# A change to a kernel

A Trainium2 kernel in Tile. Each change is traced through the code before it is run; then its result is given, and at the end why.

## The inputs

From the reference program:

~~~python
D_MODEL = 1024
BATCH = 1
SEQ = 512
DEPTH = 2
CTX_LEN = 256
GRID_W = 64
EPS = 1e-6
BRANCH_W = 512
N_BRANCH = 3
CONV_K = 4
DK_A = 128
H_A = BRANCH_W // DK_A
W_A = H_A * DK_A
CHUNK = 64
W_B = BRANCH_W
NB_B = 8
BW_B = W_B // NB_B
RGLRU_C = 8.0
DH_C = 128
H_C = BRANCH_W // DH_C
W_C = H_C * DH_C
WIN_R = 8
WIN_C = 16
QCB = 16
KCB = 32
ROPE_BASE = 10000.0
SPLIT_SIZES = (3 * W_A, W_A, 2 * H_A, 2 * H_A, W_B, W_B, 3 * W_C, W_C, N_BRANCH * D_MODEL)
N_IN = sum(SPLIT_SIZES)
kernel_name = "hybrid_gdn_rglru_natten_prefix_trunk"
_drawn_inputs = setup_inputs
def setup_inputs(seed: int = 0) -> dict:
    key = jax.random.key(seed)
    ks = jax.random.split(key, 24)
    f32 = jnp.float32
    def nrm(k, shape, s):
        return jax.random.normal(k, shape, f32) * s
    dt = jnp.exp(jax.random.uniform(ks[11], (DEPTH, 2, H_A), f32, math.log(1e-3), math.log(1e-1)))
    lam_a = jax.random.uniform(ks[19], (DEPTH, 2, W_B), f32, 0.9, 0.999) ** (1.0 / RGLRU_C)
    return {
        "x": nrm(ks[0], (BATCH, SEQ, D_MODEL), 1.0),
        "c": nrm(ks[1], (BATCH, D_MODEL), 1.0),
        "ctx": nrm(ks[2], (BATCH, CTX_LEN, D_MODEL), 1.0),
        "c_ctx": nrm(ks[3], (D_MODEL,), 1.0),
        "w_mod": nrm(ks[4], (DEPTH, D_MODEL, 3 * D_MODEL), 0.5 * D_MODEL ** -0.5),
        "b_mod": nrm(ks[5], (DEPTH, 3 * D_MODEL), 0.02),
        "g_pre": 1.0 + nrm(ks[6], (DEPTH, D_MODEL), 0.02),
        "g_post": 1.0 + nrm(ks[7], (DEPTH, D_MODEL), 0.02),
        "w_in": nrm(ks[8], (DEPTH, D_MODEL, N_IN), D_MODEL ** -0.5),
        "conv_a": nrm(ks[9], (DEPTH, CONV_K, 3 * W_A), CONV_K ** -0.5),
        "a_log": jnp.log(jax.random.uniform(ks[10], (DEPTH, 2, H_A), f32, 1.0, 16.0)),
        "dt_bias": dt + jnp.log(-jnp.expm1(-dt)),
        "onorm_a": 1.0 + nrm(ks[12], (DEPTH, DK_A), 0.02),
        "conv_b": nrm(ks[13], (DEPTH, CONV_K, W_B), CONV_K ** -0.5),
        "conv_b_bias": nrm(ks[14], (DEPTH, W_B), 0.02),
        "lru_wa": nrm(ks[15], (DEPTH, 2, NB_B, BW_B, BW_B), BW_B ** -0.5),
        "lru_ba": nrm(ks[16], (DEPTH, 2, W_B), 0.02),
        "lru_wx": nrm(ks[17], (DEPTH, 2, NB_B, BW_B, BW_B), BW_B ** -0.5),
        "lru_bx": nrm(ks[18], (DEPTH, 2, W_B), 0.02),
        "lru_lam": jnp.log(lam_a) - jnp.log1p(-lam_a),
        "rpb": nrm(ks[20], (DEPTH, H_C, 2 * WIN_R - 1, 2 * WIN_C - 1), 0.02),
        "w_branch": nrm(ks[21], (DEPTH, N_BRANCH, BRANCH_W, D_MODEL), BRANCH_W ** -0.5),
        "w_out": nrm(ks[22], (DEPTH, D_MODEL, D_MODEL), D_MODEL ** -0.5),
    }
def setup_inputs(seed=0):
    import zlib
    import numpy as np
    out = dict(_drawn_inputs(seed))
    spreads = {}
    factors = {'g_pre': 5.693,
     'g_post': 6.897,
     'a_log': 2.768,
     'onorm_a': 8.0,
     'lru_ba': 8.0,
     'lru_bx': 8.0,
     'rpb': 34.112}
    for name, (base, spread) in spreads.items():
        noise = np.random.default_rng([zlib.crc32(name.encode()), seed]).standard_normal(out[name].shape)
        drawn = base * np.exp(spread * noise) if base else spread * noise
        out[name] = __import__('jax').numpy.asarray(drawn.astype(out[name].dtype))
    for name, factor in factors.items():
        out[name] = (out[name] * factor).astype(out[name].dtype)
    return out
~~~

## The kernel

This version passes the check below. Parts that the changes do not touch are left out, as marked.

~~~python
import math
from contextlib import ExitStack
import numpy as np
import concourse.bass as bass
import concourse.tile as tile
from concourse import mybir
F32 = mybir.dt.float32
F16 = mybir.dt.float16
F32R = mybir.dt.float32r
I32 = mybir.dt.int32
AF = mybir.ActivationFunctionType
OP = mybir.AluOpType
PSUM = bass.MemoryType.PSUM
P = 128
D = 1024
KD = D // P
SEQ = 512
CTX = 256
NT = SEQ + CTX
LT = SEQ // P
TT = NT // P
DEPTH = 2
EPS = 1e-6
NH = 4
GAP = 2
FETCH = 2.0
ORDERED = {mybir.EngineType.PE, mybir.EngineType.DVE, mybir.EngineType.Activation, mybir.EngineType.Pool}
LAT = 0.2
SLACK = -0.2
FINE = ("k", "q", "v", "g")
SH = 16.0
SW = 128.0
UN = 1.0 / (SH * SW)
ORDER_F = (4, 5, 0, 1, 2, 3)
ORDER_R = (5, 4, 3, 2, 1, 0)
NEG = -1.0e30
RGLRU_C = 8.0
ATT = 1.0 / math.sqrt(128.0)
class Task:
    def __init__(self, gen, rank, at):
        self.gen, self.rank, self.at, self.gate, self.done = gen, rank, at, None, False
class Flow:
    def __init__(self):
        self.now, self.tasks = 0.0, []
        self.free, self.ready, self.used, self.near = {}, {}, {}, {}
        self.banks, self.kept, self.wire, self.ring = [None] * 5, set(), 0.0, []
        self.spent, self.touch, self.sp, self.pool = set(), {}, 0.0, []
    def spawn(self, gen, rank, delay=0.0):
        t = Task(gen, rank, self.now + delay)
        self.tasks.append(t)
        return t
# ... lines 52 to 96 left out
        end = self.free[eng] = start + us
        self.last = (start, us)
        if eng == "pool" and us > 0.25:
            self.pool = self.pool[-20:] + [(start, end)]
        for x in ins:
            self.used[x.name] = max(self.used.get(x.name, 0.0), end)
            if x.space == PSUM:
                self.touch[x.name] = (eng, end)
        for x in (aps[0], kw.get("accum_out")):
            if x is not None:
                self.ready[x.name] = end + LAT
                self.near[x.name] = eng
    def sooner(self, n, src):
        r = self.ready.get(src.name, 0.0)
        return (max(self.free.get("dve", 0.0), r) + n / 960.0 + 0.07
                < max(self.free.get("act", 0.0), r) + n / 1200.0 + 0.09)
    def fetched(self, dst, ring=False):
        at = max(self.now, self.sp)
        if ring:
            i = self.ring.index(dst.name)
            if i > 2:
                at = max(at, self.used.get(self.ring[i - 3], at))
        self.sp = at + 0.06
        self.wire = max(self.wire, at) + 4 * math.prod(dst.shape) / 357e3
        self.ready[dst.name] = self.wire + FETCH
    def slot(self):
        return len(self.ring) < 3 or self.ring[-3] in self.spent
    def freed(self, *names):
        for n in names:
            if n not in self.spent:
                yield lambda: n in self.spent
            yield self.used.get(n, 0.0) - self.now
    def product(self, dst, us):
        self.now += us
        self.ready[dst.name] = self.now + LAT
        self.near[dst.name] = "pe"
    def until(self, *tiles, slack=SLACK):
        return max(self.ready.get(t.name, 0.0) for t in tiles) - self.now - slack
    def bank_free(self, i):
        t = self.banks[i]
        if t is None:
            return 0.0
        return 1e9 if t in self.kept else self.used.get(t, self.now + 1.5)
    def room(self, n=1):
        while True:
            d = sorted(self.bank_free(i) for i in range(len(self.banks)))[n - 1] - self.now
            if d <= 0:
                return
            yield min(d, 1.0)
    def hold(self, tile_, keep):
        i = min(range(len(self.banks)), key=self.bank_free)
        self.banks[i] = tile_.name
        if keep:
            self.kept.add(tile_.name)
    def drop(self, *tiles):
        self.kept.difference_update(t.name for t in tiles)
        self.spent.update(t.name for t in tiles)
class Engine:
    def __init__(self, flow, name, eng):
        self.flow, self.name, self.eng = flow, name, eng
    def __getattr__(self, op):
        real = getattr(self.eng, op)
        def call(*args, **kw):
            self.flow.note(self.name, op, args, kw)
            return real(*args, **kw)
        return call
def ended(*tasks):
    return lambda: all(t.done for t in tasks)
def schedule(l):
    a = lambda hh: [("a", hh, w, u) for w in "kqv" for u in range(2)]
    a0, a1 = a(0), a(1)
    z = [("z", hd) for hd in range(NH)]
    kqv = [[(w, hd) for w in "kqv"] for hd in range(NH)]
    za = [("za", i) for i in range(NH)]
    s = [a0[0], z[0], a0[1], z[1], a0[2], z[2], a0[3], z[3], a0[4], kqv[0][0], a0[5]]
    s += kqv[0][1:] + kqv[1] + kqv[2]
    s += [a1[0], kqv[3][0], a1[1], kqv[3][1], a1[2], kqv[3][2], a1[3], za[0], a1[4], za[1], a1[5], ("merge",)]
    s += [("g", 2, m) for m in range(KD)] + [za[2], za[3], ("lru",)]
    s += [("zb", 0), ("xb", 0), ("xb", 1)]
    for j in range(1, 4):
        s += [("zb", j)] + [("xb", j + 1)] * (j < 3)
    s += [("g", 0, m) for m in range(KD)] + [("out",)] + [("g", 1, m) for m in range(KD)]
    return s
def chunk_of(t):
    if t[0] == "a":
        return {"q": 0, "k": 4, "v": 8}[t[2]] + 2 * t[1] + t[3]
    if t[0] == "g":
        return 40 + 8 * t[1] + t[2]
    return {"za": 12, "xb": 16, "zb": 20, "q": 24, "k": 28, "v": 32, "z": 36}[t[0]] + t[1]
def build(tc, A, out):
    nc = tc.nc
    es = ExitStack()
    fl = Flow()
    V, S, G = (Engine(fl, n, e) for n, e in (("dve", nc.vector), ("act", nc.scalar), ("pool", nc.gpsimd)))
    def pool(name, bufs=1, space=None):
        kw = {"space": space} if space is not None else {}
        return es.enter_context(tc.tile_pool(name=name, bufs=bufs, **kw))
    cons = pool("cons")
    lay = pool("lay", 2)
    wp = pool("wp", 2)
    hp = pool("hp")
    yp = pool("yp", 2)
    small = pool("small", 3)
    plat = pool("plat", 2, PSUM)
    pctx = pool("pctx", 1, PSUM)
    pot = pool("pot", 5, PSUM)
    def copy(dst, src_):
        if fl.sooner(math.prod(src_.shape[1:]), src_):
            V.tensor_copy(dst, src_)
        else:
            S.activation(dst, src_, AF.Copy)
    def mm(dst, lhsT, rhs, **kw):
        n = math.prod(rhs.shape[1:])
        nc.tensor.matmul(dst, lhsT, rhs, **kw)
        fl.product(dst, max(n, 70) * 4 / 2400.0 + 0.02 if rhs.dtype == F32 else max(n / 2400.0 + 0.004, 0.035))
    def tp(dst, src_, idt):
        nc.tensor.transpose(dst, src_, idt)
        fl.product(dst, 0.115 if src_.dtype == F32 else 0.064)
    lats, ctxs = [], []
    def lat_t(name):
        t = plat.tile([P, SEQ], F32, tag="lat", name=name)
        lats.append(t.name)
        return t
    def ctx_t(name):
        t = pctx.tile([P, CTX], F32, tag="ctx", name=name + "c")
        ctxs.append(t.name)
        return t
    def pair_t(name, wide=True):
        return lat_t(name), ctx_t(name) if wide else None
    def pst(name, shape, dt=F32, keep=False):
        t = pot.tile(shape, dt, tag="ot", name=name)
        fl.hold(t, keep)
        return t
    ident = cons.tile([P, P], F32, name="ident")
    cc = cons.tile([P, KD, 2], F32, name="cc")
    sel4 = cons.tile([P, 4], F32, name="sel4")
    def load_first():
        nc.sync.dma_start(ident, A["ident"])
        nc.sync.dma_start(cc, A["cc"])
        nc.sync.dma_start(sel4, A["sel4"])
    ident16 = cons.tile([P, P], F16, name="ident16")
    C = {}
    def raw_t(shape, name):
        t = wp.tile(shape, F32, tag="raw", name=name, bufs=3)
        fl.ring.append(t.name)
        return t
    def load_consts():
        for name, shape, dt in (("cos", [P, LT, P], F32), ("sin", [P, LT, P], F32), ("lm", [P, 2, 2, P], F16),
                                ("lmc", [P, 5, 2, 64], F16), ("bd", [P, P], F16)):
            C[name] = cons.tile(shape, dt, name=name)
            nc.sync.dma_start(C[name], A[name])
        t = raw_t([P, 5, P], "tri")
        nc.sync.dma_start(t, A["tri"])
        C["tri"] = cons.tile([P, 5, P], F32R, name="trir")
        return t
    def put_consts(t):
        V.tensor_copy(C["tri"], t)
        fl.drop(t)
        C["cum"], C["sgt"], C["ones"] = C["tri"][:, 0:2], C["tri"][:, 2:4], C["tri"][:, 4]
    def const_t(name, shape, v, dt=F32):
        t = cons.tile(shape, dt, name=name)
        V.memset(t, v)
        return t
# ... lines 260 to 262 left out
    def rsqrt(dst, v, n, tag):
        yg = small.tile([P, 2, n], F32, tag=tag + "y", name=tag + "y")
        t = small.tile([P, n], F32, tag=tag + "t", name=tag + "t")
        V.scalar_tensor_tensor(yg[:, 0].bitcast(I32), v.bitcast(I32), -0.5, magic.to_broadcast([P, n]),
                               op0=OP.mult, op1=OP.add)
        V.scalar_tensor_tensor(yg[:, 1], v, 0.5, yg[:, 0], op0=OP.mult, op1=OP.mult)
        for it in range(3):
            V.tensor_tensor(t, yg[:, 0], yg[:, 1], OP.mult)
            if it == 2:
                V.scalar_tensor_tensor(dst, t, -1.5, yg[:, 0], op0=OP.add, op1=OP.mult)
            else:
                V.scalar_tensor_tensor(yg, t[:, None, :].to_broadcast([P, 2, n]), -1.5, yg, op0=OP.add, op1=OP.mult)
    def softplus(dst, z, n, tag):
        w = small.tile([P, n], F32, tag=tag + "w", name=tag + "w", bufs=1)
        s = small.tile([P, n], F32, tag=tag + "s", name=tag + "s", bufs=1)
        q = small.tile([P, n], F32, tag=tag + "q", name=tag + "q", bufs=1)
        p = small.tile([P, n], F32, tag=tag + "p", name=tag + "p", bufs=1)
# ... lines 280 to 293 left out
    class Weights:
        def __init__(self):
            self.seq, self.raw, self.pair, self.more, self.n = [], [], [], None, 0
            for l in range(DEPTH):
                for t in schedule(l):
                    if len(t) > 1:
                        self.seq.append((A["w_in"][l, chunk_of(t)], KD, (l,) + t))
                    if t[0] == "g":
                        self.seq.append((A["w_branch"][l, t[1], t[2]], 4, (l, "b") + t[1:]))
        def load(self):
            if self.seq:
                src_, nk, key = self.seq.pop(0)
                raw = raw_t([P, nk, P], "raw")
                nc.sync.dma_start(raw, src_)
                fl.fetched(raw, True)
                self.raw.append((raw, nk, key))
        def split(self, pool_=None):
            if self.raw:
# ... lines 312 to 320 left out
                hi = (pool_ or wp).tile([P, nk, P], F16, tag="whi", name=f"whi_{key[1]}", **kw)
                lo = (pool_ or wp).tile([P, nk, P], F16, tag="wlo", name=f"wlo_{key[1]}", **kw)
# ... lines 323 to 333 left out
        def take(self, key):
            yield lambda: self.pair and self.pair[0][3]
            hi, lo, k, _ = self.pair.pop(0)
            assert k == key, (k, key)
            yield fl.until(hi)
            return hi, lo
        def ahead(self):
            def loads():
                yield fl.slot
                self.load()
            fl.spawn(loads(), 0)
            fl.spawn(self.split(), 7, 0.3)
        def widen(self, pool_):
            self.more = pool_
            if pool_ is not None:
                self.ahead()
    W = Weights()
    def seg(dst, off, w, ks, nk, xs, a, b, ahead=False):
        hi, lo = w
        for k in ks:
            for part in range(2):
                mm(dst[:, a - off:b - off], hi[:, k, :], xs(part, k, a, b), start=(k == 0 and part == 0), stop=False)
                yield 0.0
            if ahead and k == 0:
                W.ahead()
        yield fl.until(lo)
        for k in ks:
            mm(dst[:, a - off:b - off], lo[:, k, :], xs(0, k, a, b), start=False, stop=(k == nk - 1))
            yield 0.0
    def proj(nk, xs, wide, nm, key, shared=False):
        w = yield from W.take(key)
        if shared:
            yield from fl.room(1 + wide)
            lat, ctx = pst(nm, [P, SEQ], keep=True), pst(nm + "c", [P, CTX], keep=True) if wide else None
        else:
            yield from fl.freed(*lats[-2:-1])
            lat, ctx = lat_t(nm), None
        yield from seg(lat, 0, w, range(nk), nk, xs, 0, SEQ, True)
        if wide:
            if not shared:
                yield from fl.freed(*ctxs[-1:])
                ctx = ctx_t(nm)
            yield from seg(ctx, SEQ, w, range(nk), nk, xs, SEQ, NT)
        return lat, ctx
    def both(o):
        return [(p, sl) for p, sl in zip(o[::-1], (slice(SEQ, NT), slice(0, SEQ))) if p is not None]
    sc = cons.tile([P, KD, 32], F32, name="sc")
# ... lines 381 to 400 left out
    def mod_tiles(l, out_):
        out_["cond"] = lay.tile([P, KD, 3], F32, tag="cond", name=f"cond{l}")
        nc.sync.dma_start(out_["cond"], A["cond"][l])
        out_["sa"] = lay.tile([P, KD, 2], F32, tag="sa", name=f"sa{l}")
        out_["sb"] = lay.tile([P, KD, 2], F32, tag="sb", name=f"sb{l}")
    def mod_cols(l, out_, row, k0, n):
        pt = pst(f"pmt{l}", [P, n, 2, 2])
        for j in range(n):
            mm(pt[:, j].rearrange("p a b -> p (a b)"), row[:, j * P:(j + 1) * P], sel4, start=True, stop=True)
        ks = slice(k0, k0 + n)
        bias = out_["cond"][:, ks, 0:2].unsqueeze(3).to_broadcast([P, n, 2, 2])
        t = small.tile([P, 4, 2, 2], F32, tag="modt", name="modt", bufs=1)[:, :n]
        V.tensor_tensor(t, pt, bias, OP.add)
        V.tensor_scalar(out_["sb"][:, ks], t[:, :, 0], SH, None, op0=OP.mult)
        V.tensor_scalar(out_["sa"][:, ks], t[:, :, 1], 1.0, SH, op0=OP.add, op1=OP.mult)
        V.tensor_tensor(out_["sa"][:, ks], out_["sa"][:, ks],
                        out_["cond"][:, ks, 2:3].to_broadcast([P, n, 2]), OP.mult)
    def modulation(l, out_, halves, load, rowt):
        def fin(hf):
            def f(pm):
                row = rowt()
                S.activation(row, pm, AF.Copy)
                fl.drop(pm)
                yield
                mod_cols(l, out_, row, 4 * hf, 4)
            return f
        mod_tiles(l, out_)
        for hf in halves:
            yield from mod_rows(l, hf, fin(hf), load)
    def wload(l, part, k):
        raw = raw_t([P, 2, 2, 256], "wm")
        nc.sync.dma_start(raw, A["w_mod"][l, part, k])
        fl.fetched(raw, True)
        return raw
    def gate_rows(l, pp, wp_, out_, rowt):
        row = rowt()
        nc.sync.dma_start(row, A["b_gate"][l])
        def fin(pm):
            V.tensor_tensor(row, pm, row, OP.add)
            fl.drop(pm)
            gg = pp.tile([P, 2, D], F32, name="gg")
# ... lines 442 to 458 left out
        def load(l, part, i):
            t = wp_.tile([P, 2, 2, 256], F32, tag="wm", name="wm", bufs=2)
            nc.sync.dma_start(t, A["w_mod"][l, part, i])
            fl.fetched(t)
            return t
        yield from mod_rows(l, 2, fin, load, 2)
    def tile_rstd(ss, dst, scale, tag):
        v = small.tile([P, 1], F32, tag=tag + "v", name=tag + "v")
        V.scalar_tensor_tensor(v, ss, scale, eps_t, op0=OP.mult, op1=OP.add)
        rsqrt(dst, v, 1, tag)
    def normed(pp, xt, there):
        jk = pp.tile([P, 512], F16, tag="jk", name="jk")
        ss = small.tile([P, 2], F32, tag="nss", name="nss")
# ... lines 472 to 476 left out
        r = small.tile([P, 1], F32, tag="nr", name="nr")
        tile_rstd(ss[:, 0:1], r, 1.0 / D, "n")
        sq = pp.tile([P, D], F32, tag="xo", name="sq", bufs=6)
# ... lines 480 to 482 left out
    def hx(part, k, a, b):
        return st["h"][:, part, k, a:b]
    def startup(mod, firsts):
        with tc.tile_pool(name="n0", bufs=1) as pp:
            xT = pp.tile([P, KD, NT], F32, name="xT")
            h = st["h"] = hp.tile([P, 2, KD, NT], F16, tag="h", name="h0")
            xts, raws = {}, {}
            def fetch_x(ts):
                for t in ts:
                    xts[t] = pp.tile([P, D], F32, tag="xt", name="xt", bufs=TT)
                    nc.sync.dma_start(xts[t], A["xin"][t * P:(t + 1) * P, :])
                    fl.fetched(xts[t])
            def fetch_mod(q):
                for k in range(0, KD, 2):
                    raw = raws[q, k] = pp.tile([P, 2, 2, 256], F32, tag="wm", name="wm", bufs=12)
                    nc.sync.dma_start(raw, A["w_mod0"][q, k // 2])
                    fl.fetched(raw)
# ... lines 500 to 516 left out
            th = small.tile([P, KD, 2], F32, tag="modt", name="th", bufs=1)
# ... lines 518 to 523 left out
            def tiles_(ts):
                n_ = len(ts)
                ss = pp.tile([P, 4, 2], F32, tag="xss", name="xss", bufs=6)[:, :n_]
                r = pp.tile([P, 4], F32, tag="xr", name="xr", bufs=6)[:, :n_]
                for i, t in enumerate(ts):
                    yield fl.until(xts[t])
                    for n in range(2):
                        jk = pp.tile([P, 512], F16, tag="jk", name="jk")
# ... lines 532 to 546 left out
            def quarter(q, before):
# ... lines 548 to 559 left out
                row = pp.tile([P, 256], F32, tag="row", name="row")
# ... lines 561 to 581 left out
            def splits():
                for _ in range(3):
                    yield fl.until(W.raw[0][0])
                    yield from W.split(pp)
# ... lines 586 to 603 left out
    lam = cons.tile([P, DEPTH, 8], F32, name="lam")
    rate = cons.tile([P, 2 * DEPTH, 8], F32, name="rate")
    def lru_rates():
        yield fl.until(lam)
        V.tensor_scalar(lam, lam, -1.0, None, op0=OP.mult)
        flat = lambda t: t.rearrange("p a b -> p (a b)")
        yield from softplus(flat(rate[:, :DEPTH]), flat(lam), DEPTH * 8, "sp")
        V.tensor_scalar(rate[:, DEPTH:], rate[:, :DEPTH], -0.5 * RGLRU_C, None, op0=OP.mult)
        V.tensor_scalar(rate[:, :DEPTH], rate[:, :DEPTH], 0.5 * RGLRU_C, None, op0=OP.mult)
    x1 = tc.dram_tile([NT, D], F32, name="x1")
    def main():
        mod = {}
        first = yield from startup(mod, [(0,) + t for t in schedule(0)[:3]])
        for l in range(DEPTH):
            mod, first = yield from layer(l, mod, first)
    def layer(l, mod, first):
        last = l == DEPTH - 1
        ntok = SEQ if last else NT
        def zview(y, j):
            return y[:, j].rearrange("p a n -> p (a n)").bitcast(F32)
        def silu_gate(o, y, j):
            z = zview(y, j)
            for p, sl in both(o):
                S.activation(z[:, sl], p, AF.Tanh, scale=0.5 * UN)
            yield fl.until(z)
            for p, sl in both(o):
                V.scalar_tensor_tensor(z[:, sl], z[:, sl], 1.0, p, op0=OP.add, op1=OP.mult)
            fl.drop(*[p for p, _ in both(o)])
        def put_y(y, j, y32, scale):
            S.activation(y[:, j, 0, :ntok], y32[:, :ntok], AF.Copy, scale=scale)
            yield fl.until(y)
            V.scalar_tensor_tensor(y[:, j, 1, :ntok], y32[:, :ntok], scale, y[:, j, 0, :ntok],
                                   op0=OP.mult, op1=OP.subtract)
        def conv_in(pp, o, nm, bufs):
            b = pp.tile([P, NT + 8], F32, tag="cbuf", name="cb" + nm, bufs=bufs)
            for a0, a1 in ((0, 2), (2 + SEQ, 4 + SEQ), (4 + NT, 5 + NT)):
                G.memset(b[:, a0:a1], 0.0)
            scale = UN if nm == "b" else 0.5 * UN
            if o[1] is not None:
                S.activation(b[:, 4 + SEQ:4 + NT], o[1], AF.Copy, scale=scale)
            S.activation(b[:, 2:2 + SEQ], o[0], AF.Copy, scale=scale)
            fl.drop(*[p for p, _ in both(o)])
            return b
        def conv4(pp, b, n, wt, j, bias, nm, bufs):
            c = pp.tile([P, NT + 8], F32, tag="cout", name="co" + nm, bufs=bufs)
            S.activation(c[:, :n], b[:, :n], AF.Identity, scale=wt[:, j, 0:1], bias=bias)
            yield fl.until(c)
            for k in range(1, 4):
                V.scalar_tensor_tensor(c[:, :n], b[:, k:k + n], wt[:, j, k:k + 1], c[:, :n],
                                       op0=OP.mult, op1=OP.add)
                yield fl.until(c)
            return c
        def ld(name, shape, src_ap, dt=F32, bufs=2):
            t = lay.tile(shape, dt, tag=name, name=f"{name}{l}", bufs=bufs)
            nc.sync.dma_start(t, src_ap)
            return t
        def bc(name, n):
            a = A[name]
            return bass.AP(tensor=a.tensor, offset=a.offset + l * n, ap=[[0, P], [1, n]])
# ... lines 663 to 670 left out
        wah = lay.tile([P, KD, 16], F16, tag="wah", name=f"wah{l}", bufs=1)
        wal = lay.tile([P, KD, 16], F16, tag="wal", name=f"wal{l}", bufs=1)
        gst = lay.tile([P, 2, TT, 2, NH], F32R, tag="gst", name=f"gst{l}")
        egc = lay.tile([P, 2, 2, TT, NH], F32, tag="egc", name=f"egc{l}")
        bst = lay.tile([P, TT, 2, NH], F32, tag="bst", name=f"bst{l}")
        def decays():
# ... lines 677 to 689 left out
            bet = small.tile([P, TT, 8], F32, tag="bet", name="bet", bufs=1)
            S.activation(bet, pab[:, :, 0:8], AF.Exp, scale=-UN)
            zal = small.tile([P, TT, 8], F32, tag="zal", name="zal", bufs=1)
# ... lines 693 to 696 left out
            gal = small.tile([P, TT, 8], F32, tag="gal", name="gal", bufs=1)
# ... lines 698 to 702 left out
            gh = small.tile([P, TT, 8], F32R, tag="gh", name="gh", bufs=1)
# ... lines 704 to 720 left out
        def load_lw(j):
            t = rp.tile([P, 4, P], F32, tag="lw", name="lw", bufs=2)
            nc.sync.dma_start(t, A["lru_w"][l, j])
            fl.fetched(t)
            return t
        def rg_core(pp, yb, j, lwr, b, before):
            xb = yield from conv4(pp, b, NT + GAP, cvb, j, cvbb[:, j:j + 1], "b", 3)
            yield lambda: sum(xfree) == j
            xh = pp.tile([P, NT + GAP], F16, tag="xh", name="xh")
            xl = pp.tile([P, NT + GAP], F16, tag="xl", name="xl")
# ... lines 731 to 734 left out
            lw = [pp.tile([P, 4, P], F16, tag=f"lw{i}", name=f"lw{i}", bufs=2) for i in range(2)]
# ... lines 736 to 740 left out
            aa = pp.tile([P, 2, NT], F32, tag="aa", name="aa")
            zz = pp.tile([P, 2, NT], F32, tag="zz", name="zz")
            ix = pp.tile([P, 2, NT], F32, tag="ix", name="ix")
            xsegs = ((0, SEQ, 0), (SEQ, NT, SEQ + GAP))
            for d in range(2):
                tr = pp.tile([P, NT], F32, tag="tr", name="tr")
                ti = pp.tile([P, NT], F32, tag="ti", name="ti")
# ... lines 748 to 776 left out
            for d in range(2):
                hh = pp.tile([P, NT], F32, tag=("tr", "ti")[d], name="hh")
# ... lines 779 to 799 left out
        BLK = (0, 8, 24, 32)
        NAT = "p (r n c) -> p r n c"
        ROWS, COLS = "p (r g c) -> p r g c", "p (g r c) -> p r g c"
        attn_bias, biases, tables = [], [], [(hd, i) for hd in range(NH) for i in range(3)]
        def load_bias(pp):
            if tables:
                hd, i = tables.pop(0)
                t = pp.tile([P, 512], F32, tag="bias", name="bias", bufs=2)
                nc.sync.dma_start(t, A["rpb"][l, hd, :, i, :])
                fl.fetched(t)
                biases.append(t)
        def attn_block(pp, hd, n, q, kk, vt, y32, z):
# ... lines 812 to 822 left out
            pr = pp.tile([P, 512], F32, tag="pr", name="pr", bufs=2)
            sm = small.tile([P, 4], F32, tag="st", name="st")
# ... lines 825 to 838 left out
            ptt = pp.tile([P, 4, P], F32, tag="ptt", name="ptt", bufs=2)
# ... lines 840 to 847 left out
        def attn_ctx(pp, q, kk, vt, y32, z):
# ... lines 849 to 852 left out
            sm = small.tile([P, 8], F32, tag="st2", name="st2")
# ... lines 854 to 856 left out
            pr = pp.tile([P, 2, 256], F32, tag="pr", name="pr", bufs=2)
# ... lines 858 to 871 left out
            ptt = pp.tile([P, 2, 256], F32, tag="ptt", name="ptt", bufs=2)
# ... lines 873 to 879 left out
        def attn_core(pp, yc, hd, q, kk, vv, before):
            yield before
            yield fl.until(vv)
            vt = pp.tile([P, 10, P], F32, tag="vt", name="vt")
# ... lines 884 to 891 left out
            y32 = pp.tile([P, ntok], F32, tag="y32", name="y32")
# ... lines 893 to 904 left out
            yield fl.until(yc)
        def merge_in(mp, mg, br, m, o, t, first_, final, before):
            yield before
            for p, sl in both(o):
                V.scalar_tensor_tensor(mg[:, m, sl] if first_ else t[:, sl], t[:, sl], 1.0, p,
                                       op0=OP.add, op1=OP.mult)
            fl.drop(*[p for p, _ in both(o)])
            if not first_:
                yield fl.until(t)
                G.tensor_tensor(t[:, :ntok] if final else mg[:, m, :ntok], mg[:, m, :ntok], t[:, :ntok], OP.add)
            if final:
                yield fl.until(t)
                pair = mg[:, m, :].bitcast(F16)
                S.activation(pair[:, :ntok], t[:, :ntok], AF.Copy, scale=0.5 / SW)
                yield fl.until(mg)
                V.scalar_tensor_tensor(pair[:, ntok:], t[:, :ntok], 0.5 / SW, pair[:, :ntok],
                                       op0=OP.mult, op1=OP.subtract)
                merged[m] = fl.free["dve"] + LAT
        HALF = [P, 2, P]
        cbufs = []
        def tok(t_):
            return slice(t_ * P, (t_ + 1) * P)
        def at(t_):
            return lambda u: t_[:, u, :]
        HALVES = (slice(0, 64), slice(64, P))
        def mm2(name, lhs, rhs, more=(), keep=False, n=P):
            o = pst(name, [P, 2, n], keep=keep)
            terms = ((lhs, rhs),) + tuple(more)
            for u in range(2):
                for i, (a, b) in enumerate(terms):
                    mm(o[:, u, :], a(u), b(u), start=i == 0, stop=i == len(terms) - 1)
            return o
        def gdn_prep(gp, which, hl, b, half, state, before):
# ... lines 938 to 965 left out
            ss = small.tile([P, TT], F32, tag="lss", name="lss")
            r = small.tile([P, TT], F32, tag="lr", name="lr")
            tmp = gp.tile([P, LT, P], F32, tag="gm0", name="rope")
            sw = "p t (g two q) -> p (t g) two q"
            for i in (1, 0):
                for t in range(i * cut, (i + 1) * cut):
                    jk = small.tile([P, P], F16, tag="jk", name="jk", bufs=1)
# ... lines 973 to 1003 left out
        def gdn_half(gp, hh):
            half = {"hh": hh, "preps": [], "reads": []}
            for n in ("qT", "kT"):
                half[n] = gp.tile([P, 2, ntok if n == "qT" else NT], F32, tag=n, name=n)
            for n in ("kt", "vt"):
                half[n] = gp.tile([P, 2, TT, P], F32, tag=n, name=n)
            half["oa"] = gp.tile([P, 2, LT if last else TT, P], F32, tag="oa", name="oa", bufs=2)
            return half
# ... lines 1012 to 1024 left out
        def gdn_chunks(gp, half):
            oa = half["oa"]
            no = LT if last else TT
            ss = small.tile([P, 2, TT], F32, tag="oss", name="oss")
# ... lines 1029 to 1034 left out
            def finish():
                yield ended(*chains)
                for t in half["qks"]:
                    cbufs.remove(t.name)
                r = small.tile([P, 2, TT], F32, tag="orr", name="orr")
                yield fl.until(ss)
                V.tensor_scalar(ss, ss, 1.0 / P, EPS, op0=OP.mult, op1=OP.add)
                rsqrt(r.rearrange("p a b -> p (a b)"), ss.rearrange("p a b -> p (a b)"), 2 * TT, "on")
                V.tensor_tensor(oa[:, :, :no, :], oa[:, :, :no, :],
                                r[:, :, :no].unsqueeze(3).to_broadcast([P, 2, no, P]), OP.mult)
                yield fl.until(oa)
            return fl.spawn(finish(), 2)
        def gdn_direction(gp, half, d):
# ... lines 1048 to 1055 left out
            def gtile(tag, bufs=1, dt=F32):
                return gp.tile(HALF, dt, tag=f"{tag}{d}", name=tag, bufs=bufs)
            def want(s):
                return not (last and s < 2)
            def pre():
                yield ended(dcy, *preps[:4])
                for s in range(TT):
# ... lines 1063 to 1106 left out
                    if fresh:
                        kk = half["kk"][t_] = gp.tile(HALF, F32, tag="kks", name="kks", bufs=4)
                        S.activation(kk, pkk, AF.Copy)
                        if want(s):
                            if i == len(half["qks"]):
                                half["qks"].append(gp.tile([P, 3, 2, P], F32, tag="cbuf", name="qks", bufs=2))
# ... lines 1113 to 1133 left out
            def inverse(e):
                def gtile(tag, bufs=1, dt=F16, shape=HALF):
                    return gp.tile(shape, dt, tag=f"{tag}{d}{e}", name=tag, bufs=bufs)
# ... lines 1137 to 1139 left out
                for s in range(e, TT, lanes):
                    yield lambda: done["pre"] > s
                    lh, ll = aheads[s][3:5]
                    Y = gtile("Y", 2)
# ... lines 1144 to 1151 left out
                    X = gtile("X", shape=[P, 2, 2, 64])
                    for hs_ in HALVES:
                        copy(X[hs_], px[hs_, :, None, hs_].to_broadcast([64, 2, 2, 64]))
                    for n in range(5):
# ... lines 1156 to 1163 left out
                        if n < 4:
                            X = gtile("X", shape=[P, 2, 2, 64])
# ... lines 1166 to 1169 left out
                            Y = diag[1]
                            for hs_ in HALVES:
                                copy(Y[hs_, :, hs_], py[hs_, :, hs_])
                        else:
                            X = diag[0]
# ... lines 1175 to 1179 left out
                            Y = gtile("Y", 2)
# ... lines 1181 to 1188 left out
                    X = gtile("X")
                    copy(X, px)
                    py = mm2("py", at(ip), at(Y))
                    Y = gtile("Y", 2)
# ... lines 1193 to 1206 left out
            def add(t_, p, col=None):
# ... lines 1208 to 1223 left out
                if half["left"][t_] == 0:
                    yield fl.until(oa)
                    for u in range(2):
                        jk = small.tile([P, P], F16, tag="jk", name="jk", bufs=1)
# ... lines 1228 to 1283 left out
        def gdn_out(mp, half, ya, u, before):
# ... lines 1285 to 1289 left out
            y32 = mp.tile([P, NT], F32, tag="y32", name="y32")
# ... lines 1291 to 1300 left out
        def out_weights(pp, out_):
            wo = out_["wo"] = pp.tile([P, 2, KD, D], F16, name="wo")
            def load(k):
                raw = raw_t([P, D], f"rwo{l}_{k}")
                nc.sync.dma_start(raw, A["w_out"][l, k])
                fl.fetched(raw, True)
                return raw
            def put(k, raw):
                yield fl.until(raw)
                S.activation(wo[:, 0, k, :], raw, AF.Copy, scale=SW)
                yield fl.until(wo)
                V.scalar_tensor_tensor(wo[:, 1, k, :], raw, SW, wo[:, 0, k, :], op0=OP.mult, op1=OP.subtract)
                fl.drop(raw)
# ... lines 1314 to 1321 left out
        def out_tail(pp, t, py, xt, gg, h, nmod, before):
            jk = pp.tile([P, 512], F16, tag="jk", name="jk")
            ss = small.tile([P, 2], F32, tag="nss", name="nss")
# ... lines 1325 to 1329 left out
            r = small.tile([P, 1], F32, tag="nr", name="nr")
            tile_rstd(ss[:, 0:1], r, 1.0 / D, "n")
            yield lambda: len(turned) >= t - 2
            xo = pp.tile([P, D], F32, tag="xo", name="xo", bufs=6)
# ... lines 1334 to 1360 left out
            for q in range(2):
                yield fl.until(pts[q])
                hxs.append(pp.tile([P, 4, P], F32, tag="hx", name="hx", bufs=3))
# ... lines 1364 to 1373 left out
        def out_tiles(pp, mg, wo, gg, nmod):
            tails, order = {}, range(LT if last else TT)
            h = None if last else hp.tile([P, 2, KD, NT], F16, tag="h", name=f"h{l + 1}")
            for i, t in enumerate(order):
# ... lines 1378 to 1385 left out
                xt = pp.tile([P, D], F32, tag="xt", name="xt", bufs=2)
# ... lines 1387 to 1403 left out
        with ExitStack() as layer_:
            gps, ats, rgs, sps = (ExitStack() for _ in range(4))
            gp = gps.enter_context(tc.tile_pool(name=f"gd{l}", bufs=1, side="right", reuse_waits="tile"))
            ap = ats.enter_context(tc.tile_pool(name=f"at{l}", bufs=1, reuse_waits="tile"))
            dcy = fl.spawn(decays(), 1)
            halves = [gdn_half(gp, 0), None]
            yc = yp.tile([P, 4, 2, NT], F16, tag="y", name=f"yc{l}")
            ya = yb = mp = mg = rp = op = None
            core = lambda: True
            side = iter(())
            outs, qk, gates, sums = [], {}, {}, {}
            opening, need = False, None
            for tkn in schedule(l):
                kind = tkn[0]
                if kind == "merge":
                    yield core
                    ats.close()
                    mp = layer_.enter_context(tc.tile_pool(name=f"mg{l}", bufs=1, reuse_waits="tile"))
                    mg = mp.tile([P, KD, ntok], F32, name="mg")
                    rowt = lambda: mp.tile([P, NT], F32, tag="y32", name="row")[:, :512]
# ... lines 1424 to 1432 left out
                if kind == "out":
                    for need in side:
                        if need is not None:
                            yield fl.until(need)
                    need = None
                    yield core
                    rgs.close()
                    op = layer_.enter_context(tc.tile_pool(name=f"op{l}", bufs=1, side="right", reuse_waits="tile"))
                    side = out_weights(op, nxt)
                    continue
                if kind == "za" and ya is None:
                    ya = yp.tile([P, 4, 2, NT], F16, tag="y", name=f"ya{l}")
                if kind == "g":
                    if need is not None:
                        yield fl.until(need)
                    need = next(side, None)
                if kind == "xb" and tkn[1]:
                    lwr = load_lw(tkn[1])
                if kind in ("xb", "zb") and rp is not None:
                    if need is not None:
                        yield fl.until(need)
                    need = next(side, None)
                wide = kind in ("k", "v", "xb") or (kind == "a" and tkn[2] != "q") or not last
                o = first.pop(0) if first else (yield from proj(KD, hx, wide, "_".join(map(str, (l,) + tkn)),
                                                                (l,) + tkn))
                if kind == "zb" and yb is None:
                    yb = yp.tile([P, 4, 2, NT], F16, tag="y", name=f"yb{l}")
                if opening and kind == "xb":
                    opening = False
                    yield ended(*outs)
                    gps.close()
                    ggp = layer_.enter_context(tc.tile_pool(name=f"gg{l}", bufs=1, side="right", reuse_waits="tile"))
                    sp = sps.enter_context(tc.tile_pool(name=f"sp{l}", bufs=1, reuse_waits="tile"))
                    layer_.callback(sps.close)
                    W.widen(sp)
                    rp = rgs.enter_context(tc.tile_pool(name=f"rg{l}", bufs=1, side="right", reuse_waits="tile"))
                    side = gate_rows(l, ggp, rp, nxt, rowt)
                if kind == "a":
                    if halves[tkn[1]] is None:
                        yield ended(*halves[0]["chains"])
                        halves[1] = gdn_half(gp, 1)
                    yield from gdn_front(gp, halves[tkn[1]], tkn[2], tkn[3], o)
                elif kind in ("z", "za", "zb"):
                    gates[tkn] = fl.spawn(silu_gate(o, {"z": yc, "za": ya, "zb": yb}[kind], tkn[1]), 6)
                elif kind == "k":
                    if tkn[1] == 0:
                        load_bias(ap)
                        load_bias(ap)
                    qk["k"] = ap.tile([P, NT], F32, tag="kk", name="kk", bufs=2)
                    S.activation(qk["k"][:, SEQ:], o[1], AF.Copy, scale=UN)
                    S.activation(qk["k"][:, :SEQ].rearrange(COLS, g=8, r=8), o[0].rearrange(ROWS, g=8, r=8), AF.Copy,
                                 scale=UN)
                    fl.drop(*o)
                elif kind == "q":
                    yield core
                    q = qk["q"] = ap.tile([P, ntok], F32, tag="q", name="q")
                    if not last:
                        S.activation(q[:, SEQ:], o[1], AF.Copy, scale=UN * ATT)
                    S.activation(q[:, :SEQ].rearrange("p (n r c) -> p r n c", n=4, r=8),
                                 o[0].rearrange("p (r n c) -> p r n c", n=4, r=8), AF.Copy, scale=UN * ATT)
                    fl.drop(*[p for p, _ in both(o)])
                elif kind == "v":
                    vv = ap.tile([P, NT], F32, tag="vv", name="vv")
                    S.activation(vv[:, SEQ:], o[1], AF.Copy, scale=UN)
                    S.activation(vv[:, :SEQ].rearrange(COLS, g=8, r=8), o[0].rearrange(ROWS, g=8, r=8), AF.Copy, scale=UN)
                    fl.drop(*o)
                    core = ended(fl.spawn(attn_core(ap, yc, tkn[1], qk["q"], qk["k"], vv, core), 4))
                elif kind == "xb":
                    if tkn[1] == 0:
                        lwr = load_lw(0)
                    b = conv_in(rp, o, "b", 2)
                    core = ended(fl.spawn(rg_core(rp, yb, tkn[1], lwr, b, core), 4))
                elif kind == "g":
                    br, m = tkn[1:]
                    t = mp.tile([P, NT], F32, tag="mt", name="mt", bufs=2)
                    for p, sl in both(o):
                        S.activation(t[:, sl], p, AF.Tanh, scale=0.5 * UN)
                    fl.drop(*[p for p, _ in both(o)])
                    if need is not None:
                        yield fl.until(need)
                    need = next(side, None)
                    y = (ya, yb, yc)[br]
                    o = yield from proj(4, lambda part, k, a, b: y[:, k, part, a:b], not last, f"b{l}_{br}_{m}",
                                        (l, "b", br, m), br != 2)
                    sums[m] = fl.spawn(merge_in(mp, mg, br, m, o, t, br == 2, br == 1,
                                                ended(*([sums[m]] if m in sums else []))), 5)
                    if m == KD - 1:
                        for need in side:
                            if need is not None:
                                yield fl.until(need)
                        need = None
            if not last:
                W.ahead()
            yield ended(*nxt["puts"])
            h, tails = yield from out_tiles(op, mg, nxt["wo"], nxt["gg"], nxt)
            if last:
                yield ended(*tails.values())
                return None, None
            st["h"], st["src"] = h, x1
            ws = []
            for tkn in schedule(l + 1)[:3]:
                ws.append((yield from W.take((l + 1,) + tkn)))
            W.widen(None)
            ks = range(KD)
            yield from fl.freed(*lats[-2:], *ctxs[-1:])
            os_ = [pair_t("f0"), (lat_t("f1"), pst("f1c", [P, CTX], keep=True))]
            yield ended(*[tails[t] for t in range(LT)])
            for o, w in zip(os_, ws):
                yield from seg(o[0], 0, w, ks, KD, hx, 0, SEQ)
            yield from fl.room(2)
            os_.append((pst("f2", [P, SEQ], keep=True), pst("f2c", [P, CTX], keep=True)))
            yield from seg(os_[2][0], 0, ws[2], ks, KD, hx, 0, SEQ)
            for t in range(LT, TT):
                yield ended(tails[t])
                for o, w in zip(os_, ws):
                    yield from seg(o[1], SEQ, w, ks, KD, hx, t * P, (t + 1) * P)
                    if t == TT - 1 and w is ws[0]:
                        W.load()
                        fl.spawn(W.split(), 7)
            W.load()
        return nxt, os_
    with tc.manual_schedule(engines=ORDERED):
        fl.spawn(main(), 9)
        fl.run()
    es.close()
_N = np.arange
def _constants():
    f32 = np.float32
    c = {"ident": np.eye(P, dtype=f32)}
    c["sel4"] = np.zeros((P, 4), f32)
    c["selg"] = np.zeros((P, 2, 2, P), f32)
    for s in range(2):
        for n in range(2):
            c["sel4"][64 * n + s, 2 * n + s] = c["sel4"][64 * n + 32 + s, 2 * n + s] = 1.0
            c["selg"][64 * n + s, n, s] = c["selg"][64 * n + 32 + s, n, s] = 1.0
    inv = (f32(10000.0) ** (-_N(32, dtype=f32) / f32(32))).astype(f32)
    pos = _N(SEQ)
    cs, sn = np.zeros((SEQ, P), f32), np.zeros((SEQ, P), f32)
    for half, p_ in enumerate((pos // 64, pos % 64)):
        ang = p_.astype(f32)[:, None] * inv
        o = 64 * half
        cs[:, o:o + 32] = cs[:, o + 32:o + 64] = np.cos(ang)
        sn[:, o:o + 32], sn[:, o + 32:o + 64] = -np.sin(ang), np.sin(ang)
    c["cos"] = cs.reshape(LT, P, P).transpose(1, 0, 2)
    c["sin"] = sn.reshape(LT, P, P).transpose(1, 0, 2)
    r, q = _N(P)[:, None], _N(P)[None, :]
    c["tri"] = np.stack([r <= q, r >= q, r > q, r < q, r == r + 0 * q], 1).astype(f32)
    lm = np.zeros((P, 7, 2, P), np.float16)
    for n in range(7):
        b = 1 << n
        low = (r // (2 * b) == q // (2 * b)) & ((r & b) != 0) & ((q & b) == 0)
        lm[:, n, 0] = (r == q) * 1.0 - low
        lm[:, n, 1] = (r == q) * 1.0 - low.T
    c["lm"] = lm[:, (0, 6)]
    half = np.arange(P)[:, None] // 64 * 64 + np.arange(64)
    c["lmc"] = lm[np.arange(P)[:, None], 1:6, :, half].transpose(0, 2, 3, 1)
    c["bd"] = (r // 64 == q // 64).astype(np.float16)
    return c
def _layout(i):
    a = {k: np.asarray(v) for k, v in i.items()}
    L = DEPTH
    o = {}
    o["xin"] = np.concatenate([a["x"][0], a["ctx"][0]], 0)
    o["cc"] = np.stack([a["c"][0].reshape(KD, P), a["c_ctx"].reshape(KD, P)], -1).transpose(1, 0, 2)
# ... lines 1597 to 1643 left out
def kernel(**inputs):
# ... lines 1645 to 1648 left out
    for name, v in _layout(inputs).items():
        arrays[f"in_{name}"] = v
        aps[name] = nc.dram_tensor(f"in_{name}", v.shape, mybir.dt.from_np(v.dtype), kind="ExternalInput").ap()
    out = nc.dram_tensor("out_x", (SEQ, D), F32, kind="ExternalOutput").ap()
# ... lines 1653 to 1657 left out
~~~

## The check

Each version is built for the chip and then run in the instruction-level simulator with its race detector on. The run must end, and the outputs must be finite and agree with the reference within bounds. A version can fail by a data race, a semaphore race, a deadlock, NaN or inf, wrong values, a read of memory that it has not written, or a refusal by the build. The simulator fills memory that was never written with NaN and refuses most reads of bytes that still belong to an earlier tile. Tile gives a tile its slot at its first write; tiles of one tag take their slots in the order in which the code first writes them, while other ready work may be reordered; a deadlock over slots is found when the kernel is built.

## Change 1, to the kernel above

~~~diff
--- before.py
+++ after.py
@@ -175,7 +175,8 @@
     s += [("zb", 0), ("xb", 0), ("xb", 1)]
     for j in range(1, 4):
         s += [("zb", j)] + [("xb", j + 1)] * (j < 3)
-    s += [("g", 0, m) for m in range(KD)] + [("out",)] + [("g", 1, m) for m in range(KD)]
+    s += [("g", 0, m) for m in range(KD)] + [("g", 1, m) for m in range(2)] + [("out",)]
+    s += [("g", 1, m) for m in range(2, KD)]
     return s
 def chunk_of(t):
     if t[0] == "a":
~~~

### Trace

1. The single hunk is in `schedule`. `("out",)` moves from before all `("g", 1, m)` tokens to between m = 1 and m = 2. No shape or tag changes. It moves `yield core`, `rgs.close()`, the opening of pool `op{l}` and the start of `out_weights`. It touches `yb`, pools `rg`, `op`, `mg`, and the `raw` ring.

2. Weight order. `Weights.__init__` appends only tokens with `len(t) > 1`, so `("out",)` never enters `seq`. The order stays g0 0..7, g1 0, g1 1, g1 2..7, each followed by its `"b"` entry. `assert k == key` in `take` sees the same keys. `schedule(l + 1)[:3]` is untouched. This closes.

3. Side generator. By g0 m = 7, where `for need in side` would drain any rest, `gate_rows` is exhausted. At g1 m = 0 and m = 1, `next(side, None)` runs on an exhausted generator and returns None. After "out", six g1 tokens give 12 calls instead of 16, and the loop at m = 7 would drain any rest. All loads are therefore requested before `ended(*nxt["puts"])`. The body around the puts is left out; the printed `load` uses the three-buffer `raw` tag and `put` drops the tile after its last read. Nothing printed makes an earlier put need a later load.

4. Pools. `rg` now stays open for two more tokens, and `op` still opens only after `yield core` and `rgs.close()`. `mp` already holds `mg` and `mt` through the g0 tokens. The peak of `rg` beside `mg` already exists during g0, and the peak of `op` beside `mg` is unchanged. The right stack closes `rg` before opening `op`. No growth.

5. PSUM. For br = 1, `shared` is true only for the branch product, as for br = 0. `fl.room(1 + wide)` waits for one or two of five banks, and `merge_in` drops them. If `rg_core` still runs, it meets the same mixture as in g0. Closed.

6. Merge. `sums[m]` for br = 1 waits on the br = 0 merge of that m. The in-place F16 conversion touches `mg[:, m]` only. `mt` has two buffers, rotating as before. The move changes none of this.

7. The read of `yb`. For br = 1 the matmuls read `y[:, k, part, a:b]` with `y = yb`, k = 0..3. The writer is `rg_core` for each j, and `core` is the ended condition of j = 3. The old order met `yield core` before any g1 token. Now m = 0 and m = 1 are emitted with no explicit test of `core`. Does anything else hold them? `W.take`, `fl.freed`, and `fl.room` do not name `yb`. If the writes of j = 3 were emitted later than the read, the read would see unwritten bytes or the earlier tile in the two-slot `y` tag. Tile orders only by traced accesses, so it would not repair this. The guard is gone; emission time decides.

8. Emission time in layer 0. From `mm`, a 512-column product costs 0.217 µs and a 256-column one 0.111 µs. A wide projection is 24 of each, 7.9 µs; a wide branch product is 12 of each, 3.9 µs. Eight g0 tokens take about 94 µs after zb 3, and six xb/zb tokens after xb 0 take about 47 µs. The four cores have about 141 µs plus their own matmul time.

9. Emission time in layer 1. z and g are narrow: 5.2 + 2.6 = 7.8 µs per g0 token, about 62 µs in total, with roughly 39 µs for the xb/zb tokens. The first g1 projection adds 5.2 µs before `yb` is read, and k = 3 comes fourth. The budget is about 107 µs, plus the cores' own matmuls and bank waits. The core processes NT = 768 columns twice per j: a DVE pass costs about 0.8 µs, and the visible part has three conv passes. Its body is partly left out. Some twenty passes give roughly 20 to 25 µs per j, or 80 to 100 µs for four. Core has rank 4 against main's 9. The margin is positive but modest.

10. Weighing. Order, side, pools, PSUM and merge close. The riskiest access is the g1 m = 0 read of `yb[:, 3]` in layer 1. Only elapsed emission time over eight g0 tokens covers it, not a condition. The likelier forecast is that j = 3 is emitted earlier and Tile then orders the matmuls after its writes. If that fails, a read of unwritten or stale `yb` bytes comes first.

Verdict before the run: it passes the check (chance of passing: 57 in 100).

### Result

The version produced NaN or inf.

~~~text
NonfiniteError: yb1_19313 has 991 nan elements, 1.51214599609375%
~~~

## Trying a fix

Steps 7 and 10: the read precedes `put_y`. In `yb1`, 991 is 1.512% of 65,536, a [128, 512] F16 slice, near the 1/64 expected when `zview`'s F32 gate bytes are read as F16. The first br = 1 token must wait on `core`; here, keeping `out` moved.

~~~diff
--- before.py
+++ after.py
@@ -1448,4 +1448,6 @@
                         yield fl.until(need)
                     need = next(side, None)
+                if kind == "g" and tkn[1] == 1:
+                    yield core
                 if kind == "xb" and tkn[1]:
                     lwr = load_lw(tkn[1])
~~~

The wait restores the earlier ordering between the j = 3 core and every read of `yb`, in both layers. It stands before `W.take` and before any bank of the token is held, so the core can finish. `core` then stays true, and `out` still comes after m = 1. The remaining risk is the output weights, with 12 calls of `side` plus the drain, and the later swap of `rg` for `op`; the failing version already built with both. Chance of passing: 87 in 100.

The patched version passed the check.

The pass confirms that a wait on `core` before the first reader of `yb` cures the fault; the patched version was not run on a chip. That `put_y` is the late write is likely and no more, since its call in `rg_core` is left out. The message does not name j either; j = 3 is the last core to end, and the wait covers all four. "The first br = 1 token must wait on `core`" is too strong: only its branch product reads `yb`. The patch gives up the overlap of the m = 0 gate projection with the core; the wait could stand just before that product.

## Why change 1 failed

The rule comes from the code and from how Tile tracks accesses: Tile orders a read against writes traced before it, so a read emitted too early is correctly synchronised to the wrong contents. Before the change, the `yield core` of the `"out"` branch stood ahead of every br = 1 token and gave that order. A chip would execute the same misplaced matmul on gate bits, so it would be harmed too (not run).

The trace in hindsight. Step 7 found the cause, "The guard is gone; emission time decides", but steps 8 to 10 traded it for an estimate. Step 9 assumed "Some twenty passes give roughly 20 to 25 µs per j", a count no printed line supports, and ignored that main and the cores advance on separate conditions in `Flow`. A modelled margin is not an ordering.

Step 7 was also wrong that an early read would meet "unwritten bytes or the earlier tile". `zview(y, j)` puts float32 gates in those bytes, and `zb` 3 comes before g0. In layer 1 they fill all of part 0, which the first matmul on each k reads, and the first 256 columns of part 1; only the rest of part 1 is unwritten. Step 10 repeats the forecast of "unwritten or stale `yb` bytes" for the first read.

The arithmetic of steps 8 and 9 for the main task recounts correctly; the core side was unsupported. Steps 2 to 6 name no second fault, and the pass of the patched version, which keeps `out` after m = 1, shows none.

To carry over. When a token carrying a `yield` on a task moves past a reader of that task's output, require another condition, direct or through another task, that cannot hold before that output's writes are emitted; do not accept an emission-time estimate. Check also what an aliased view, such as `zview`, leaves in the bytes meanwhile.
